# A change to a kernel

A Trainium2 kernel in raw Bass. Each change is traced through the code before it is run; then its result is given, and at the end why.

## The inputs

From the reference program:

~~~python
D_MODEL = 1024
BATCH = 1
SEQ = 512
DEPTH = 1
DN_HEADS = 4
DN_HEAD_DIM = 128
DN_WIDTH = DN_HEADS * DN_HEAD_DIM
DN_CONV = 5
DN_CHUNK = 64
N_DIR = 2
SWA_Q_HEADS = 8
SWA_KV_HEADS = 2
SWA_HEAD_DIM = 64
SWA_WIDTH = SWA_Q_HEADS * SWA_HEAD_DIM
SWA_KV_WIDTH = SWA_KV_HEADS * SWA_HEAD_DIM
WINDOW = 128
BLOCK = 128
ROPE_THETA = 10000.0
EPS = 1e-6
MIX_WIDTH = DN_WIDTH + SWA_WIDTH
SPLITS = (DN_WIDTH, DN_WIDTH, DN_WIDTH, DN_WIDTH, N_DIR * DN_HEADS, N_DIR * DN_HEADS,
          SWA_WIDTH, SWA_KV_WIDTH, SWA_KV_WIDTH, SWA_WIDTH)
IN_WIDTH = 4 * DN_WIDTH + 2 * N_DIR * DN_HEADS + 2 * SWA_WIDTH + 2 * SWA_KV_WIDTH
MIX_WIDTH_2 = D_MODEL
ATT_WIDTH = MIX_WIDTH_2 // 2
GMLP_WIDTH = MIX_WIDTH_2 - ATT_WIDTH
ATT_HEAD_DIM = 64
N_ATT_HEADS = ATT_WIDTH // ATT_HEAD_DIM
N_GMLP_GROUPS = 8
GMLP_GROUP_DIM = GMLP_WIDTH // N_GMLP_GROUPS
CHUNK = 128
Q_BLOCK = 128
D_FF = 2816
CONV_WIDTH = 3
Q_END = ATT_WIDTH
K_END = 2 * ATT_WIDTH
V_END = 3 * ATT_WIDTH
def setup_inputs(seed=0):
    out = dict(first_inputs(seed))
    for name, value in second_inputs(seed + 1).items():
        if name != "x":
            out[name + "_2"] = value
    return out
def setup_inputs(seed=0):
    import zlib
    import numpy as np
    out = dict(_drawn_inputs(seed))
    spreads = {}
    factors = {'norm_w': 3.627,
     'dn_out_norm_w': 5.81,
     'swa_q_norm_w': 8.0,
     'swa_k_norm_w': 8.0,
     'swa_sinks': 8.0,
     'norm_mix_g_2': 3.922,
     'gmlp_norm_g_2': 31.745,
     'norm_ffn_g_2': 13.064,
     'conv_b_2': 27.709,
     'norm_final_g_2': 21.596,
     'b_spatial_2': 4.2,
     'b_forget_2': 3.957}
    for name, (base, spread) in spreads.items():
        noise = np.random.default_rng([zlib.crc32(name.encode()), seed]).standard_normal(out[name].shape)
        drawn = base * np.exp(spread * noise) if base else spread * noise
        out[name] = __import__('jax').numpy.asarray(drawn.astype(out[name].dtype))
    for name, factor in factors.items():
        out[name] = (out[name] * factor).astype(out[name].dtype)
    return out
~~~

## The kernel

This version passes the check below. Parts that the changes do not touch are left out, as marked.

~~~python
import math
import numpy as np
import concourse.bass as bass
from concourse import mybir
F32 = mybir.dt.float32
F32R = mybir.dt.float32r
BF16 = mybir.dt.bfloat16
ALU = mybir.AluOpType
ACT = mybir.ActivationFunctionType
AX = mybir.AxisListType
KB = 1024
BASE = 16512
# ... lines 13 to 15 left out
T = 512
# ... lines 17 to 21 left out
def unit_plan():
    plan = []
    tok1 = [("w_in", range(k, k + 2), cols, sum(w for _, w in cols)) for cols in P1_TOK for k in range(0, 8, 2)]
    plan += tok1[:8]
    for c in P1_CH:
        plan.append(("w_in", range(8), [c], 128))
    plan += tok1[8:]
    for n in range(2):
        for k in MIX_K:
# ... lines 31 to 37 stand in the diff
        for k in range(0, 8, 2):
            plan.append(("w_out_2", range(k, k + 2), [(n * 512, 512)], 512))
    for j in range(22):
        for half in range(2):
            plan.append(("w_up_2", range(8), [(half * 2816 + j * 128, 128)], 128))
    for k in range(22):
        plan.append(("w_down_2", range(k, k + 1), [(0, 1024)], 1024))
    return plan
def pack_weights(mats):
    parts = []
    for name, ks, cols, width in unit_plan():
        m = mats[name]
        u = np.zeros((128, len(ks), width), np.float32)
# ... lines 51 to 57 stand in the diff
CF = {}
_at = 0
for _name, _w in (("ident", 128), ("triU", 128), ("triL", 128), ("SL", 128), ("SU", 128), ("ones", 128),
                  ("LM", 14 * 128), ("cos", 256), ("sin", 256)):
    CF[_name] = (_at, _w)
    _at += _w
NCF = _at
def const_tile():
# ... lines 66 to 68 left out
    put = lambda name, v: c.__setitem__((slice(None), slice(CF[name][0], CF[name][0] + CF[name][1])), v)
# ... lines 70 to 76 left out
    for d in range(2):
        for lvl in range(7):
            s = 1 << lvl
            a, b = (i, j) if d == 0 else (j, i)
            lm.append(((a // (2 * s) == b // (2 * s)) & ((a // s) % 2 == 0) & ((b // s) % 2 == 1)) | (i == j))
# ... lines 82 to 86 left out
    tok = lambda a: a.reshape(4, 128, 64).transpose(1, 0, 2).reshape(128, 256)
    put("cos", tok(np.concatenate([cos, cos], axis=1)))
    put("sin", tok(np.concatenate([-sin, sin], axis=1)))
# ... lines 90 to 99 left out
PP = {"norm_w": (0, 8), "dn_conv_w": (24, 60),
      "conv_w_2": (84, 132), "conv_b_2": (216, 44), "b_spatial_2": (260, 8), "b_forget_2": (268, 1)}
NPP = 272
# ... lines 103 to 107 left out
    def then_inc(self, sem, n):
        return self
# ... lines 110 to 117 left out
    def up(self, key):
        self.n += 1
        assert self.value.setdefault(key, self.n) == self.n, (self.sem.name, key)
        return self.sem
    def at(self, key):
        return self.sem, self.value.get(key, 1)
# ... lines 124 to 126 left out
    def wait_ge(self, sem, value):
        if self.seen.get(sem.name, 0) < value:
            self.seen[sem.name] = value
            self.e.wait_ge(sem, value)
class Ring:
    def __init__(self, emptied, held, at):
        self.emptied, self.held, self.at = emptied, held, at
# ... lines 134 to 141 left out
        self.at[key] = (b, self.emptied[b])
# ... lines 143 to 147 left out
def program(nc, x, xt, wflat, cfd, ppd, prd, wsd, tbd, seld, out):
    psum = [nc.alloc_psum_tensor(f"bank{i}", [128, 512], F32) for i in range(8)]
    def sb(name, shape, dt, kb):
        return nc.alloc_sbuf_tensor_at(name, shape, dt, offset=BASE + int(round(kb * KB)))
    NS = 4
    RAW = [sb(f"raw{i}", [128, 1024], F32, 4 * i) for i in range(NS)]
    WH = [sb(f"wh{i}", [128, 1024], F32R, 16 + 4 * i) for i in range(NS)]
# ... lines 155 to 180 left out
    def pp(name, i=0, n=1, parts=128):
        a, _ = PP[name]
        return PT_[0:parts, a + i:a + i + n]
# ... lines 184 to 187 left out
    XH = zb("xh", [128, 8, 512], F32R, 0)
    XL = zb("xl", [128, 8, 512], F32R, 16)
# ... lines 190 to 228 left out
        at = dict(zip(("XF", "DD", "MR", "DT"), at))
# ... lines 230 to 246 left out
    WS = sb("ws", [128, 8, 128], F32, C0 + 3)
    TB = sb("tb", [128, 896], F32, C0 + 7)
# ... lines 249 to 256 left out
    VG = zb("vg", [128, 4, 512], F32, 96)
    ATT = zb("att", [128, 4, 512], F32, 104)
    SELF = zb("self", [96, 1024], F32, 112)
    LF = zb("lf", [8, 512], F32, 116)
    LG = zb("lg", [8, 512], F32, 118)
    VSQ = [zb(f"vsq{i}", [128, 512], F32, 88 + 2 * i) for i in range(2)]
    PTH = zb("pth", [128, 5, 384], F32R, 112)
    PTL = zb("ptl", [128, 5, 384], F32R, 118.5)
# ... lines 265 to 283 left out
    s_w = [sem(f"s_w{i}") for i in range(NS)]
# ... lines 285 to 291 left out
    w_hi, w_lo, dense = mark("w_hi"), mark("w_lo"), mark("dense")
    norm_a, norm_v, norm_p = mark("norm_a"), mark("norm_v"), mark("norm_p")
    turned, x_hi, x_lo = mark("turned"), mark("x_hi"), mark("x_lo")
    conv_a, conv_v, conv_s = mark("conv_a"), mark("conv_v"), mark("conv_s")
    qk_p, qk_a, qk_v, qk_g = mark("qk_p"), mark("qk_a"), mark("qk_v"), mark("qk_g")
    tok_p, tok_a = mark("tok_p"), mark("tok_a")
    gate_p, gate_a, gate_v = mark("gate_p"), mark("gate_a"), mark("gate_v")
    rope_p, rope_a, rope_v, rope_g = mark("rope_p"), mark("rope_a"), mark("rope_v"), mark("rope_g")
    proj = mark("proj")
# ... lines 301 to 305 left out
    fg_p, fg_a, fg_v = mark("fg_p"), mark("fg_a"), mark("fg_v")
    fa_p, fa_a, fa_v, fa_g = mark("fa_p"), mark("fa_a"), mark("fa_v"), mark("fa_g")
    qk_hi, qk_lo, v_lo = mark("qk_hi"), mark("qk_lo"), mark("v_lo")
    gm_p, gm_a, gm_v, gm_g = mark("gm_p"), mark("gm_a"), mark("gm_v"), mark("gm_g")
    ffn_a, ffn_v, act_hi, act_lo = mark("ffn_a"), mark("ffn_v"), mark("act_hi"), mark("act_lo")
    fin_a, fin_v, fin_g = mark("fin_a"), mark("fin_v"), mark("fin_g")
    plan = unit_plan()
# ... lines 313 to 317 left out
    U_Z, U_OUT, U_V2, U_F, U_VG, U_U2, U_OUT2, U_UP, U_DOWN = 24, 28, 36, 40, 45, 53, 57, 65, 109
# ... lines 319 to 330 left out
    BANK = {}
# ... lines 332 to 334 left out
    do = lambda *a: ORDER.append(a)
# ... lines 336 to 348 left out
    def split(which, tb, half):
# ... lines 350 to 352 left out
        for _ in range(n):
# ... lines 354 to 359 left out
    def tok(u0, which, ks, n, by):
        for tb in range(4):
# ... lines 362 to 376 left out
    for tb in range(4):
# ... lines 378 to 381 left out
        for tb in range(4):
# ... lines 383 to 413 left out
        for tb in range(4):
# ... lines 415 to 418 left out
        for tb in range(4):
# ... lines 420 to 503 left out
        for tb in range(4):
# ... lines 505 to 584 left out
        for tb in range(4):
# ... lines 586 to 623 left out
    for tb in (1, 2, 0, 3):
        split("m1", tb, 0)
    while step(go):
        pass
    def out_last(i, u0, src, which, ks):
        for tb in range(4):
            G.take(("tok", u0, tb), (resid, (u0, tb)), True)
        w_ahead(u0 + 2)
        do("last0", u0, src, ks)
        w_ahead(u0 + 3)
        for tb in range(4):
            do("last", u0, tb, src, ks)
# ... lines 636 to 640 left out
            G.let_go(("tok", u0, tb))
            if tb > 1:
                split(which, tb - 2, 0)
                split(which, tb - 2, 1)
# ... lines 645 to 648 left out
    def late(which, tb):
        split(which, tb, 0)
        split(which, tb, 1)
    out_last(1, U_OUT + 4, "m1", "n1", SLOTM)
    do("gain", 2)
    do("fa_const")
    for tb in range(4):
        G.take(("tok", U_V2, tb), (v_lo, (tb, 1)), True)
    w_ahead(U_V2 + 2)
    do("tok_a", U_V2, 0, "n1", SLOT0, 512)
    late("n1", 2)
    do("tok_a", U_V2, 1, "n1", SLOT0, 512)
    late("n1", 3)
    w_ahead(U_V2 + 3)
    for tb in (2, 3):
        for i in range(2):
            do("tok_b", U_V2, i, "n1", SLOT0, 512, tb)
    for i in (2, 3):
        w_ahead(U_V2 + i + 2)
        do("tok", U_V2, i, "n1", SLOT0, 512)
    for tb in range(4):
# ... lines 670 to 676 stand in the diff
        for n in range(6):
            if n < 4:
                do("gm_sq", n)
            if n > 1:
                do("gm_sum", n - 2)
            yield
        do("gm_root")
        yield
        do("gm_rec")
        for n in range(6):
            yield
            if n < 4:
                do("gm_gain", n)
            if n > 1:
                do("gm_norm", n - 2)
    def gm_units():
        for g in range(8):
# ... lines 694 to 700 stand in the diff
    gg = gmlp()
    def qk_units(j):
        for what in range(2):
            u = U_QK2[j] + what
            w_ahead(u + 2)
            G.take(("ch", u), (qk_lo, ("k" if what else "q", j)))
            for part in range(4):
                do("ch_part", u, "n1", part)
# ... lines 709 to 713 left out
    def tok_parts(u0, name):
        for tb in range(4):
            G.take(("tok", u0, tb), (proj, (name, tb)))
        for i in range(4):
            w_ahead(u0 + i + 2)
            for tb in range(4):
                do("tok_b", u0, i, "n1", SLOT0, 512, tb)
# ... lines 721 to 723 left out
    for n, _ in enumerate(in_turn(qk_units(0), qk_units(1))):
        if n == 3:
            G.take("cum_a", (fg_a, "lt"))
            do("cum_a")
        if n == 7:
            G.take("cum_b", (fg_v, "c"))
# ... lines 730 to 732 left out
        if n == 13:
            for b in FA_S + (FA_T, FA_O):
                BANK[("fa", b)] = (b, emptied[b])
            assert BANK[("ch", U_QK2[1] + 1)][0] not in FA_S + (FA_T, FA_O)
# ... lines 737 to 762 left out
    for tb in range(4):
# ... lines 764 to 776 left out
    for tb in range(4):
# ... lines 778 to 816 left out
    for tb in range(4):
# ... lines 818 to 820 left out
    def x_at(X, which, tb, half):
        slot = slot_of[which]
        a, d_ = slot[half * 4], slot[half * 4 + 2]
        ts = slice(tb * 128, (tb + 1) * 128)
# ... lines 825 to 840 left out
    def sync_engine(e):
        on = On(e)
        def load(u):
            on.wait_ge(*w_lo.at(u - NS)) if u >= NS else None
# ... lines 845 to 847 left out
            e.dma_start(RAW[u % NS][:, 0:widths[u]], src).then_inc(s_w[u % NS], 16)
# ... lines 849 to 855 left out
        def begin():
            load_xt(0)
            e.dma_start(RAW[0][:, 512:1024], unit0[:, 512:1024]).then_inc(s_w[0], 16)
# ... lines 859 to 878 left out
        def b2_load():
# ... lines 880 to 887 left out
            e.dma_start(WS[:], wsd).then_inc(s_b2, 16)
# ... lines 889 to 902 left out
            on.wait_ge(*fin_v.at(("out", tb, 1)))
            e.dma_start(ov[:, tb, 512:1024], OUT[:, tb, 512:1024]).then_inc(s_out[1], 16)
        def end():
            on.wait_ge(s_out[0], 64)
            on.wait_ge(s_out[1], 64)
        return dict(begin=begin, load=load, x_again=x_again, b2_load=b2_load, twice=twice, gain=gain, finish=finish, end=end)
    def pool_engine(e):
        on = On(e)
# ... lines 911 to 916 stand in the diff
            cols = slice(k * 512, (k + 1) * 512)
            e.tensor_tensor(WL[0][:, cols], RAW[0][:, cols], WH[0][:, cols].bitcast(F32), ALU.subtract).then_inc(
                w_lo.up(0 if k else "first"), 1)
        def qexp(j):
            if j % 2 == 0:
                on.wait_ge(*qk_a.at(("exp", j)))
                e.tensor_tensor(QK[:, j, :], QK[:, j, :], SL8[j][:], ALU.mult).then_inc(qk_g.up(j), 1)
        def rope_sq(tb):
# ... lines 925 to 934 left out
        def inv_decay(cb, d):
# ... lines 936 to 938 left out
            if cb in (1, 2):
                on.wait_ge(*dense.at((U_Z + 1, 3)))
# ... lines 941 to 948 left out
        def inv_m(cb):
            for d in range(2):
                mp = h3(MP[cb][:, d, :])
                on.wait_ge(*inv_v.at(("m0", cb, d)))
                e.tensor_tensor(mp, mp, bc4(cf("ident")), ALU.add).then_inc(inv_g.up(("m", cb, d)), 1)
# ... lines 954 to 965 left out
        def scan_keys(d, r):
# ... lines 967 to 973 left out
            on.wait_ge(*tok_a.at(("k", cb)))
            on.wait_ge(*tok_a.at(("v", cb)))
# ... lines 976 to 994 left out
        def gm_sq(n):
            on.wait_ge(*proj.at(("vg", n)))
            on.wait_ge(*fg_v.at("lo"))
            if n > 1:
                on.wait_ge(*gm_v.at(("ss", n - 2)))
            e.tensor_tensor(VSQ[n % 2][:], VG[:, n, :], VG[:, n, :], ALU.mult).then_inc(gm_g.up(("sq", n)), 1)
        def gm_gain(tb):
            on.wait_ge(*gm_v.at(("ss", 3)))
            on.wait_ge(s_params, 32)
            e.tensor_tensor(VG[:, tb, :], VG[:, tb, :], pr("gmlp_norm_g_2"), ALU.mult).then_inc(gm_g.up(("gain", tb)), 1)
# ... lines 1005 to 1009 left out
        return dict(finish=finish, prep=prep, prep_half=prep_half, qexp=qexp, rope_sq=rope_sq, inv_decay=inv_decay, inv_m=inv_m, inv_mt=inv_turn_mask, z_gain=z_gain, swa_o=swa_o,
                    scan_keys=scan_keys, gm_w=gm_w, gm_sq=gm_sq, gm_gain=gm_gain, fa_norm=fa_norm)
    def scalar_engine(e):
        on = On(e)
        def act(out_, in_, f, up, **k):
            return e.activation(out_, in_, f, **k).then_inc(up, 1)
        def begin():
            e.dma_start(RAW[0][:, 0:512], unit0[:, 0:512]).then_inc(s_w_first, 16)
# ... lines 1018 to 1032 left out
        def prep(u):
            n = widths[u]
            on.wait_ge(*in_w(u))
            if u >= NS:
                on.wait_ge(*dense.at(USED[u - NS]))
# ... lines 1038 to 1050 left out
        def split(which, tb, half):
# ... lines 1052 to 1057 left out
            else:
                on.wait_ge(*dense.at({"n1": (U_OUT + 7, tb), "m2": (U_U2 + 3, 3), "n2": (U_OUT2 + 7, tb)}[which]))
# ... lines 1060 to 1071 left out
        def qsum(j):
# ... lines 1073 to 1079 left out
        def to_tok(what, cb):
# ... lines 1081 to 1106 left out
        def rope_t(i):
            b, _ = BANK[("rope", i)]
            on.wait_ge(*rope_p.at(i))
            on.wait_ge(*(tok_p.at(("v", 3)) if i == 4 else w_lo.at(U_Z + 2 + i // 2)))
# ... lines 1111 to 1117 left out
        def tok(u0, i, which, ks, n):
# ... lines 1119 to 1122 left out
        def tok_end(u0, tb):
            b, _ = BANK[("tok", u0, tb)]
            on.wait_ge(*dense.at((u0 + 3, tb)))
# ... lines 1126 to 1149 left out
        def inv_m(cb):
            for d in range(2):
                on.wait_ge(*inv_g.at(("m", cb, d)))
                act(WORK[cb]["MR"][d][:], MP[cb][:, d, :], ACT.Copy, inv_a.up(("mr", cb, d)))
        def inv_turn(cb):
            for d in range(2):
                b, _ = BANK[("inv", cb, "dd", 0, d)]
                on.wait_ge(*inv_p.at(("dd", cb, 0, d)))
                act(WORK[cb]["DD"][d][:], psum[b][:, :], ACT.Copy, inv_a.up(("dd", cb, 0, d)))
        def inv_d(cb, lvl):
            W = WORK[cb]
            for d in range(2):
                b, _ = BANK[("inv", cb, "dt", lvl, d)]
                on.wait_ge(*inv_p.at(("dt", cb, lvl, d)))
                act(W["DT"][d][:], psum[b][:, :], ACT.Copy, inv_a.up(("dt", cb, lvl, d)))
            b, _ = BANK[("inv", cb, "dd", lvl, 1)]
            on.wait_ge(*inv_p.at(("dd", cb, lvl, 1)))
            act(W["DD"][1][:], psum[b][:, :], ACT.Copy, inv_a.up(("dd", cb, lvl, 1)))
# ... lines 1168 to 1175 left out
        def swa_t(n):
            if n % 2:
# ... lines 1178 to 1181 left out
                act(PMT[n % 2][:, 0:nk], psum[6][:, 0:nk], ACT.Copy, swa_a.up(("pt", n)))
# ... lines 1183 to 1187 left out
        def scan_keys(d, r):
            if r:
# ... lines 1190 to 1192 left out
                act(SCAN[d]["NW"][:], psum[b][:, :], ACT.Copy, scan_a.up(("nw", d, r)), scale=-1.0)
        def scan_vn(d, r):
# ... lines 1195 to 1199 left out
            act(SCAN[d]["VN"][:], psum[b][:, :], ACT.Copy, scan_a.up(("vn", d, r)))
        def scan_o(d, r):
            if o_first(d, r):
                b, _ = BANK[("av", d, r)]
                on.wait_ge(*scan_p.at(("av", d, r)))
                act(O[:, chunk(d, r), :], psum[b][:, :], ACT.Copy, scan_a.up(("o0", d, r)))
        def dn_sq(cb):
            on.wait_ge(*scan_v.at(o_last(cb)))
            for h in range(4):
                act(OT[:, h * 128:(h + 1) * 128], O[:, cb, h * 128:(h + 1) * 128], ACT.Square, dn_a.up(("sq", cb, h)),
                    accum_out=RO[:, cb, h:h + 1])
# ... lines 1211 to 1216 stand in the diff
            act(LG[:], LG[:], ACT.Ln, fg_a.up("ln"), bias=1.0)
        def cum_a():
            b, _ = BANK["cum_a"]
            on.wait_ge(*fg_p.at("lt"))
            act(LT[:].rearrange("p t h -> p (t h)"), psum[b][:, 0:32], ACT.Copy, fg_a.up("lt"))
        def gelu(u0, tb):
            name, X = ("u2", U2) if u0 == U_U2 else ("vg", VG)
            b, _ = BANK[("tok", u0, tb)]
            on.wait_ge(*dense.at((u0 + 3, tb)))
            if u0 == U_U2:
                on.wait_ge(*gm_v.at(("ss", 3)))
            act(X[:, tb, :], psum[b][:, :], ACT.Gelu_apprx_tanh, proj.up((name, tb)))
        def qk2(j, what):
            u = U_QK2[j] + what
            b, _ = BANK[("ch", u)]
            on.wait_ge(*dense.at((u, 0)))
# ... lines 1233 to 1235 left out
            for i, half in ((0, slice(0, 64)), (1, slice(64, 128))):
                act(X[j % 2][half, i, :], psum[b][half, :], ACT.Copy, qk_hi.up((name, j, i)), scale=1.0 if what else 0.125)
# ... lines 1238 to 1245 left out
        def fa_t(n):
            qb, h = 3 - n % 4, n // 4
            on.wait_ge(*fa_p.at(("t", n)))
            if n == 0:
                on.wait_ge(*fg_v.at("sel"))
            elif n % 4 == 0:
                on.wait_ge(*fa_p.at(("o", h - 1)))
            act(pt_at(PTH, qb), pt_from(n), ACT.Copy, fa_a.up(("pt", n)))
        def fa_o_(h):
            lo = slice(0, 64) if h % 2 else slice(64, 128)
            to = slice(64, 128) if h % 2 else slice(0, 64)
            on.wait_ge(*fa_p.at(("o", h)))
            act(ATT[to, h // 2, :], psum[FA_O][lo, :], ACT.Copy, fa_a.up(("o", h)))
        def fa_split(j):
            on.wait_ge(*fa_v.at(("o", 2 * j + 1)))
            on.wait_ge(*dense.at((U_U2 + 3, 3)))
            act(XH[:, j, :], ATT[:, j, :], ACT.Copy, x_hi.up(("m2", j)))
        def gm_root():
            on.wait_ge(*gm_v.at(("ss", 3)))
            act(VSS[:], VSS[:], ACT.Sqrt, gm_a.up("root"), bias=eps, scale=1.0 / 64)
        def up_post(j):
            for half, T_, c in ((0, TA, j), (1, TGG, 22 + j)):
                u = U_UP + 2 * j + half
                b, _ = BANK[("ch", u)]
                on.wait_ge(*dense.at((u, 0)))
                if j == 0:
                    on.wait_ge(*x_lo.at(("n2", 3, 1)))
                elif j > 1:
                    on.wait_ge(*ffn_v.at(("ac", j - 2)))
                act(T_[j % 2][:], psum[b][:, :], ACT.Identity, ffn_a.up((j, half)), scale=pp("conv_w_2", 88 + c), bias=pp("conv_b_2", c))
            on.wait_ge(*ffn_v.at((j, 1, 1)))
            act(TGG[j % 2][:], TGG[j % 2][:], ACT.Silu, ffn_a.up(("silu", j)))
        def a_prep(k):
            on.wait_ge(*ffn_v.at(("ac", k)))
            if k >= NA:
                on.wait_ge(*dense.at((U_DOWN + k - NA, 0)))
            else:
                on.wait_ge(*x_lo.at(("n2", 3, 1)))
            act(AH[k % NA][:], AC[:, k, :], ACT.Copy, act_hi.up(k))
        def finish(tb):
            for n in range(2):
                on.wait_ge(*fin_v.at(("h", tb, n)))
                on.wait_ge(*dense.at((U_DOWN - 1, 0)))
# ... lines 1289 to 1300 left out
        return dict(begin=begin, x_split=x_split, rms_row=rms_row, prep=prep, prep_half=prep_half, stat=stat, split=split, conv=conv, square=square, qsum=qsum, qexp=qexp, to_tok=to_tok,
                    gate1=gate1, gate2=gate2, rope_root=rope_root, rope_t=rope_t, tok=tok, tok_end=tok_end, inv_decay=inv_decay, inv_m=inv_m, inv_turn=inv_turn,
                    inv_d=inv_d, swa_s=swa_s, swa_t=swa_t, swa_o=swa_o, scan_keys=scan_keys, scan_v=scan_vn, scan_o=scan_o,
                    dn_sq=dn_sq, forget=forget, cum_a=cum_a, gelu=gelu, qk2=qk2, fa_exp=fa_exp, fa_t=fa_t, fa_o=fa_o_, fa_split=fa_split,
                    gm_root=gm_root, up_post=up_post,
                    a_prep=a_prep, finish=finish)
    def vector_engine(e):
        on = On(e)
        def tt(out_, a, b, op, up):
            return e.tensor_tensor(out_, a, b, op).then_inc(up, 1)
        def ts(out_, a, s1, s2, op0, up, *op1):
            return e.tensor_scalar(out_, a, s1, s2, op0, *op1).then_inc(up, 1)
        def stt(out_, a, s, b, op0, op1, up):
            return e.scalar_tensor_tensor(out_, a, s, b, op0, op1).then_inc(up, 1)
        def begin():
# ... lines 1316 to 1329 left out
        def split(which, tb, half):
# ... lines 1331 to 1343 left out
        def conv_rms(j):
            p = psum[BANK[("ch", U_CH + j)][0]]
            on.wait_ge(*norm_a.at("rb"))
            on.wait_ge(*dense.at((U_CH + j, 0)))
            tt(p[:, :], p[:, :], RB[:], ALU.mult, conv_v.up((j, 0)))
        def conv(j):
# ... lines 1350 to 1352 left out
            for n, i in enumerate((0, 1, 3, 4)):
                lo, hi, sh = max(0, 2 - i), min(T, T + 2 - i), i - 2
# ... lines 1355 to 1400 left out
        def rope_sq(tb):
            on.wait_ge(*rope_g.at(("sq", tb)))
            e.tensor_reduce(SSQ[:, tb, :], (R1, R2)[tb % 2][:].rearrange("p (h d) -> p h d", d=64), AX.X, ALU.add).then_inc(
# ... lines 1404 to 1439 left out
        def inv_decay(cb, d):
# ... lines 1441 to 1443 left out
            if cb in (1, 2):
                on.wait_ge(*dense.at((U_Z, 3)))
            tt(h3(WORK[cb]["EE"][d][:]), h3(psum[b][:, :]), b4r(NGC[:, d, cb, :]), ALU.add, inv_v.up(("ee0", cb, d)))
        def inv_kq(cb):
            b, _ = BANK[("inv", cb, "q")]
            on.wait_ge(*inv_p.at(("q", cb)))
            on.wait_ge(*dense.at((U_Z + 3, 3)))
# ... lines 1451 to 1516 left out
        def scan_o(d, r):
            cb = chunk(d, r)
            W = SCAN[d]
            col = lambda t_, h: t_[:, d, cb, h:h + 1]
            if r < 3:
# ... lines 1522 to 1528 left out
                for h in range(4):
                    up = scan_v.up(("s", d, r) if h == 3 else ("s", d, r, h))
                    if r:
                        stt(hs(W["S"], h), hs(W["S"], h), col(EL, h), hs(psum[b], h), ALU.mult, ALU.add, up)
                    else:
                        e.tensor_copy(hs(W["S"], h), hs(psum[b], h)).then_inc(up, 1)
            o = O[:, cb, :]
            if not o_first(d, r):
# ... lines 1537 to 1539 left out
                tt(o, o, psum[b][:, :], ALU.add, scan_v.up(("o0", d, r)))
            if r:
# ... lines 1542 to 1544 left out
                for h in range(4):
                    stt(hs(o, h), hs(psum[b], h), col(EG, h), hs(o, h), ALU.mult, ALU.add,
                        scan_v.up(("o", d, r) if h == 3 else ("o", d, r, h)))
        def dn_mul(cb):
# ... lines 1549 to 1553 left out
            for h in range(4):
                c = slice(h * 128, (h + 1) * 128)
                stt(MIX[:, cb, c], O[:, cb, c], RO[:, cb, h:h + 1], MIX[:, cb, c], ALU.mult, ALU.mult,
                    dn_v.up(("mix", cb) if h == 3 else ("mix", cb, h)))
        def add_h(u0, tb, n, key):
            b, _ = BANK[("tok", u0, tb)]
            hv = H[:, tb, n * 512:(n + 1) * 512]
            on.wait_ge(*dense.at(key))
            on.wait_ge(s_xagain, 16)
            tt(hv, hv, psum[b][:, :], ALU.add, resid.up((u0, tb)))
        def tok(u0, i, which, ks, n):
# ... lines 1565 to 1567 left out
            if i == 3 and u0 == U_V2:
                for tb in range(4):
                    p4 = psum[BANK[("tok", u0, tb)][0]][:, :].rearrange("p (h g d) -> p h g d", g=2, d=64)
                    v4 = VV[:, tb].rearrange("p (h g) n -> p h g n", g=2)
                    on.wait_ge(*proj.at(("v2h", tb)))
                    tt(v4[:, :, 0, 64:128], p4[:, :, 0], v4[:, :, 0, 0:64].bitcast(F32), ALU.subtract, v_lo.up((tb, 0)))
                    tt(v4[:, :, 1, 0:64], p4[:, :, 1], v4[:, :, 1, 64:128].bitcast(F32), ALU.subtract, v_lo.up((tb, 1)))
        def resid_(u0, tb, n):
            add_h(u0, tb, n, (u0 + 3, tb))
        def fa_const():
            on.wait_ge(*rope_v.at(("qo", 3)))
            e.memset(C3[:], 0.0).then_inc(fg_v.up("c3"), 1)
# ... lines 1580 to 1586 stand in the diff
            ts(LF[:], LF[:], 0.0, None, ALU.min, fg_v.up("neg"))
            on.wait_ge(*fg_v.at("neg"))
            on.wait_ge(*fg_a.at("ln"))
            tt(LF[:], LF[:], LG[:], ALU.subtract, fg_v.up("lf"))
        def cum_b():
            b, _ = BANK["cum_b"]
            hi, mid, lo = C3[0:8, :], C3[32:40, :], C3[64:72, :]
            on.wait_ge(*fg_p.at("c"))
            e.tensor_copy(LF[:], psum[b][0:8, :]).then_inc(fg_v.up("c"), 1)
            on.wait_ge(*fg_v.at("c"))
            e.tensor_copy(hi, LF[:]).then_inc(fg_v.up("hi"), 1)
            on.wait_ge(*fg_v.at("hi"))
            tt(LG[:], LF[:], hi, ALU.subtract, fg_v.up("d1"))
            on.wait_ge(*fg_v.at("d1"))
            e.tensor_copy(mid, LG[:]).then_inc(fg_v.up("mid"), 1)
            on.wait_ge(*fg_v.at("mid"))
            e.tensor_copy(LF[:], mid).then_inc(fg_v.up("mid32"), 1)
            on.wait_ge(*fg_v.at("mid32"))
            tt(LG[:], LG[:], LF[:], ALU.subtract, fg_v.up("d2"))
            on.wait_ge(*fg_v.at("d2"))
            e.tensor_copy(lo, LG[:]).then_inc(fg_v.up("lo"), 1)
            on.wait_ge(s_b2, 48)
            e.tensor_copy(SEL[:].rearrange("p h n -> p (h n)"), SELF[:]).then_inc(fg_v.up("sel"), 1)
        def qk2(j, what):
            b, _ = BANK[("ch", U_QK2[j] + what)]
# ... lines 1612 to 1614 left out
            if what == 0:
                q = QS[j % 2]
                on.wait_ge(*qk_hi.at(("q", j, 0)))
                stt(q[64:128, 0, :], top, 0.125, q[0:64, 0, :].bitcast(F32), ALU.mult, ALU.subtract, qk_lo.up(("q", j, 0)))
                on.wait_ge(*qk_hi.at(("q", j, 1)))
                stt(q[0:64, 1, :], bot, 0.125, q[64:128, 1, :].bitcast(F32), ALU.mult, ALU.subtract, qk_lo.up(("q", j)))
            else:
                k, l = KH2[j % 2], KL2[j % 2]
                on.wait_ge(*qk_hi.at(("k", j, 0)))
                tt(l[0:64, 0, :], top, k[0:64, 0, :].bitcast(F32), ALU.subtract, qk_lo.up(("k", j, 0)))
                on.wait_ge(*qk_hi.at(("k", j, 1)))
                tt(l[64:128, 1, :], bot, k[64:128, 1, :].bitcast(F32), ALU.subtract, qk_lo.up(("k", j)))
# ... lines 1627 to 1635 left out
        def fa_t(n):
# ... lines 1637 to 1640 left out
            tt(pt_at(PTL, qb), pt_from(n), pt_at(PTH, qb).bitcast(F32), ALU.subtract, fa_v.up(("pt", n)))
        def fa_o_(h):
            to = slice(64, 128) if h % 2 else slice(0, 64)
            a = ATT[to, h // 2, :]
            on.wait_ge(*fa_a.at(("o", h)))
            tt(a, psum[FA_O][to, :], a, ALU.add, fa_v.up(("o", h)))
        def fa_split(j):
            on.wait_ge(*x_hi.at(("m2", j)))
            tt(XL[:, j, :], ATT[:, j, :], XH[:, j, :].bitcast(F32), ALU.subtract, x_lo.up(("m2", j)))
        def gm_sum(n):
            on.wait_ge(*gm_g.at(("sq", n)))
            e.tensor_reduce(VSS[:, n, :], VSQ[n % 2][:].rearrange("p (g n) -> p g n", g=8), AX.X, ALU.add).then_inc(gm_v.up(("ss", n)), 1)
        def gm_rec():
            on.wait_ge(*gm_a.at("root"))
            e.reciprocal(VSS[:], VSS[:]).then_inc(gm_v.up("r"), 1)
        def gm_norm(tb):
            v8 = VG[:, tb, :].rearrange("p (g n) -> p g n", g=8)
            on.wait_ge(*gm_v.at("r"))
            on.wait_ge(*gm_g.at(("gain", tb)))
            tt(v8, v8, VSS[:, tb, :].unsqueeze(2).broadcast_to([128, 8, 64]), ALU.mult, gm_v.up(("vg", tb)))
        def gm(g):
            b, _ = BANK[("gm", g)]
            o = psum[b][:, (g % 2) * 256:(g % 2) * 256 + 256]
            on.wait_ge(*gm_p.at(g))
            on.wait_ge(*proj.at(("u2", 3)))
            u = U2[:, :, g * 64:(g + 1) * 64]
            stt(u, o.rearrange("p (t n) -> p t n", t=4), pp("b_spatial_2", g), u, ALU.add, ALU.mult, gm_v.up(("m", g)))
        def up_post(j):
            for half, T_, c in ((0, TA, j), (1, TGG, 22 + j)):
                b, _ = BANK[("ch", U_UP + 2 * j + half)]
                dst = T_[j % 2]
                on.wait_ge(*ffn_a.at((j, half)))
                for i in range(2):
                    sh = 2 - i
                    if i:
                        on.wait_ge(*ffn_v.at((j, half, 0)))
                    stt(dst[:, sh:T], psum[b][:, 0:T - sh], pp("conv_w_2", i * 44 + c), dst[:, sh:T], ALU.mult, ALU.add,
# ... lines 1678 to 1680 left out
        def a_prep(k):
            on.wait_ge(*act_hi.at(k))
            tt(AL[k % NA][:], AC[:, k, :], AH[k % NA][:].bitcast(F32), ALU.subtract, act_lo.up(k))
        def finish(tb):
            for n in range(2):
                b, _ = BANK[("down", 2 * tb + n)]
                hv = H[:, tb, n * 512:(n + 1) * 512]
                on.wait_ge(*dense.at((NU - 1, 2 * tb + n)))
                tt(hv, hv, psum[b][:, :], ALU.add, fin_v.up(("h", tb, n)))
            rr = SF[:, tb, 2:3]
            on.wait_ge(*fin_a.at(("sq", tb, 1)))
            tt(rr, SF[:, tb, 0:1], SF[:, tb, 1:2], ALU.add, fin_v.up(("ss", tb)))
# ... lines 1693 to 1696 left out
            for n in range(tb // 3, 2):
                c = slice(n * 512, (n + 1) * 512)
                stt(OUT[:, tb, c], H[:, tb, c], rr, GAIN[:, c], ALU.mult, ALU.mult, fin_v.up(("out", tb, n)))
        return dict(begin=begin, x_split=x_split, conv_rms=conv_rms, scale=scale, split=split, masks=masks, conv=conv, qexp=qexp, gate1=gate1, gate2=gate2, rope_sq=rope_sq,
                    rope_root=rope_root, rope_scale=rope_scale, rope=rope, rope_t=rope_t, inv_decay=inv_decay, inv_kq=inv_kq, inv_m=inv_m,
                    inv_mt=inv_mt, inv_x=inv_x, inv_d=inv_d, inv_x7=inv_x7, inv_t=inv_t, swa_s=swa_s, swa_t=swa_t, swa_o=swa_o,
                    scan_o=scan_o, dn_mul=dn_mul, tok=tok, resid=resid_, fa_const=fa_const, forget=forget, cum_b=cum_b, qk2=qk2, fa_s=fa_s,
                    fa_norm=fa_norm, fa_t=fa_t, fa_o=fa_o_, fa_split=fa_split, gm_sum=gm_sum, gm_rec=gm_rec, gm_norm=gm_norm, gm=gm, up_post=up_post, a_prep=a_prep,
                    finish=finish)
    def tensor_engine(e):
        on = On(e)
        def mm(o, l, r_, start, stop, part=False):
            return e.matmul(o, l, r_, start=start, stop=stop, skip_group_check=part)
        def mm3(o, lh, ll, rh, rl, start, stop):
            mm(o, lh, rh, start, False)
            mm(o, lh, rl, False, False)
            return mm(o, ll, rh, False, stop)
        def tr(o, in_):
            return e.transpose(o, in_, cf("ident")[0:in_.shape[0], 0:in_.shape[0]])
        def bank(key):
            b, before = BANK[key]
            if before:
                on.wait_ge(*before[0].at(before[1]))
            return psum[b]
        def split(which, tb, half):
            src = {"m1": MIX, "n1": XS2, "m2": U2, "n2": XS3}[which]
            ready = {"n1": (norm_v, ("xs", 1, tb)), "n2": (norm_v, ("xs", 2, tb)),
                     "m1": (swa_g, tb) if half else (dn_v, ("mix", tb)), "m2": (gm_v, ("m", 7))}[which]
            on.wait_ge(s_ident, 16)
            on.wait_ge(*ready[0].at(ready[1]))
            p = bank((which, tb, half))
# ... lines 1728 to 1731 left out
        def rms_row():
            p = bank("rb")
# ... lines 1734 to 1738 left out
        def x_ready(which, tb, k):
            return ("n0", k) if which == "n0" else (which, tb, k // 4)
        def ch(u, which, halves):
            p = bank(("ch", u))
            on.wait_ge(*w_lo.at(u))
            n = T // halves
            for half in range(halves):
                tsl = slice(half * n, (half + 1) * n)
                for k in range(8):
                    for tb in range(half * 4 // halves, (half + 1) * 4 // halves):
# ... lines 1749 to 1754 stand in the diff
            on.wait_ge(*w_lo.at(u))
            for k in (2 * part, 2 * part + 1):
                for tb in range(4):
                    on.wait_ge(*x_lo.at(x_ready(which, tb, k)))
                c = slice(k * 128, (k + 1) * 128)
                t = mm3(p[:, :], WH[u % NS][:, c], WL[u % NS][:, c], XH[:, k, :], XL[:, k, :], k == 0, k == 7)
            if part == 3:
                t.then_inc(dense.up((u, 0)), 1)
        def part(u0, i, tb, which, ks, n):
            u = u0 + i
            first, last = i == 0, i == 3
            slot = slot_of[which]
            tsl = slice(tb * 128, (tb + 1) * 128)
            if first:
                p = bank(("tok", u0, tb))
            else:
                p = psum[BANK[("tok", u0, tb)][0]]
            on.wait_ge(*w_lo.at(u))
            for k in range(2):
                c = slice(k * n, (k + 1) * n)
                on.wait_ge(*x_lo.at(("m2", ks[i] + k) if which == "m2" and ks[i] < 4 else x_ready(which, tb, ks[i] + k)))
                s = slot[ks[i] + k]
                t = mm3(p[:, 0:n], XH[:, s, tsl], XL[:, s, tsl], WH[u % NS][:, c], WL[u % NS][:, c], first and k == 0, last and k == 1)
            t.then_inc(dense.up((u, tb)), 1)
        def tok(u0, i, which, ks, n):
            for tb in range(4):
                part(u0, i, tb, which, ks, n)
        def begin():
            on.wait_ge(*const_set.at("zero"))
            for _ in range(3):
                mm(psum[7][:, :], ZERO[:, 0:128], ZERO[:], True, True)
        def tok_first():
            for k in range(2):
                on.wait_ge(*w_lo.at(0 if k else "first"))
                on.wait_ge(*x_lo.at(("n0", k)))
                c = slice(k * 512, (k + 1) * 512)
                for tb in range(4):
                    p = psum[BANK[("tok", 0, tb)][0]]
                    tsl = slice(tb * 128, (tb + 1) * 128)
                    t = mm3(p[:, :], XH[:, k, tsl], XL[:, k, tsl], WH[0][:, c], WL[0][:, c], k == 0, False)
                    if k:
                        t.then_inc(dense.up((0, tb)), 1)
        def tok_a(u0, i, which, ks, n):
            part(u0, i, 0, which, ks, n)
            part(u0, i, 1, which, ks, n)
        def tok_b(u0, i, which, ks, n, tb):
            part(u0, i, tb, which, ks, n)
        def last0(u0, which, ks):
            for tb in range(4):
                part(u0, 0, tb, which, ks, 512)
        def last(u0, tb, which, ks):
            for i in (1, 2, 3):
                part(u0, i, tb, which, ks, 512)
        def pair(half, u):
            tsl = slice(half * 256, half * 256 + 256)
            p = bank(("ch", u))
            on.wait_ge(*w_lo.at(u))
            for k in range(8):
                for tb in (2 * half, 2 * half + 1):
                    on.wait_ge(*x_lo.at(("n2", tb, k // 4)))
                c = slice(k * 128, (k + 1) * 128)
                t = mm3(p[:, tsl], WH[u % NS][:, c], WL[u % NS][:, c], XH[:, k, tsl], XL[:, k, tsl], k == 0, k == 7)
            if half:
                t.then_inc(dense.up((u, 0)), 1)
        def qsum(j):
# ... lines 1820 to 1822 left out
            mm(p[:, :], cf("ones"), SL8[j][:], True, True).then_inc(qk_p.up(j), 1)
        def to_tok(what, cb):
# ... lines 1825 to 1833 left out
        def gate2():
# ... lines 1835 to 1839 left out
            mm(p[:, 32:64], cf("ones"), GG[:].rearrange("p d c h -> p (d c h)"), True, True).then_inc(gate_p.up("sum"), 1)
# ... lines 1841 to 1921 left out
        def swa_s(n):
# ... lines 1923 to 1928 left out
            else:
                p = bank(("swa", 5))
                on.wait_ge(*rope_v.at(("lo", 4, 1)))
# ... lines 1932 to 1986 left out
        def scan_o(d, r):
# ... lines 1988 to 2005 left out
            for h in range(4):
                t = mm(hs(p, h), AT[cb][:, d, h * 128:(h + 1) * 128], hs(W["VN"], h), True, True)
            t.then_inc(scan_p.up(("av", d, r)), 1)
        def cum_a():
            p = bank("cum_a")
            on.wait_ge(*fg_v.at("lf"))
            for tb in range(4):
                t = tr(p[:, tb * 8:(tb + 1) * 8], LF[:, tb * 128:(tb + 1) * 128])
            t.then_inc(fg_p.up("lt"), 1)
        def cum_b():
            p = bank("cum_b")
            on.wait_ge(*fg_a.at("lt"))
            on.wait_ge(s_b2, 48)
            for tb in range(4):
                n0 = tb * 128
                t = mm(p[0:8, n0:512], LT[:, tb, :], TB[:, 384:896 - n0], tb == 0, True, tb > 0)
            t.then_inc(fg_p.up("c"), 1)
        def fa_s(n):
# ... lines 2024 to 2027 left out
            if n < 2:
                bank(("fa", FA_S[n]))
                on.wait_ge(*fg_v.at("sel"))
# ... lines 2031 to 2037 left out
            mm(p[:, 0:nk], q, KH2[j][:, i, 0:nk], True, False)
            mm(p[:, 0:nk], q, KL2[j][:, i, 0:nk], False, False)
            mm(p[:, 0:nk], SEL[:, h, :], C3[:, 0:nk], False, True)
            mm(p[:, nk - 128:nk], IDb[:], NUb[:], False, True, True).then_inc(fa_p.up(("s", n)), 1)
        def fa_t(n):
# ... lines 2043 to 2045 left out
            else:
                bank(("fa", FA_T))
# ... lines 2048 to 2051 left out
        def fa_o_(h):
            p = psum[FA_O]
            if h == 0:
                bank(("fa", FA_O))
# ... lines 2056 to 2058 left out
            on.wait_ge(*fa_v.at(("pt", 4 * h + 3)))
            hi, lo = (t_[:].rearrange("p k n -> p (k n)") for t_ in (PTH, PTL))
            for k in range(4):
                c = slice(k * 512, k * 512 + (4 - k) * 128)
                mm(p[:, k * 128:512], VV[:, k, h, :], hi[:, c], k == 0, False, k > 0)
                t = mm(p[:, k * 128:512], VV[:, k, h, :], lo[:, c], False, True, k > 0)
            t.then_inc(fa_p.up(("o", h)), 1)
        def gm(g):
            p = bank(("gm", g))
            o = p[:, (g % 2) * 256:(g % 2) * 256 + 256]
            on.wait_ge(*gm_v.at(("vg", 3)))
            on.wait_ge(*gm_g.at(("w", 1)))
            mm(o, WS[:, g, :], VG[:, :, g * 64:(g + 1) * 64], True, True).then_inc(gm_p.up(g), 1)
        def down_mm(k, i):
            tb, n = i // 2, i % 2
            u = U_DOWN + k
            tsl = slice(tb * 128, (tb + 1) * 128)
            c = slice(n * 512, (n + 1) * 512)
            p = bank(("down", i)) if k == 0 else psum[BANK[("down", i)][0]]
            on.wait_ge(*w_lo.at(u))
            on.wait_ge(*act_lo.at(k))
            return mm3(p[:, :], AH[k % NA][:, tsl], AL[k % NA][:, tsl], WH[u % NS][:, c], WL[u % NS][:, c], k == 0, k == 21)
        def down(k):
            for i in range(8):
                t = down_mm(k, i)
            t.then_inc(dense.up((U_DOWN + k, 0)), 1)
        def down_last(tb):
            if tb == 0:
                for n in range(2):
                    for k in range(18, 21):
                        down_mm(k, n)
            for n in range(2):
# ... lines 2091 to 2097 stand in the diff
    engines = (tensor_engine, scalar_engine, vector_engine, pool_engine, sync_engine)
    def run(engine, e):
        steps = engine(e)
        for name, *a in ORDER:
            if name in steps:
                steps[name](*a)
    for engine in engines:
        run(engine, Dry())
# ... lines 2106 to 2123 left out
def lay_out(a):
    mats = {k: a[k][0] for k in ("w_in", "w_out", "w_in_2", "w_out_2", "w_up_2", "w_down_2")}
    pp = np.zeros((128, NPP), np.float32)
    def put(name, v):
        at, w = PP[name]
        pp[:v.shape[0], at:at + w] = v
# ... lines 2130 to 2134 left out
    put("b_forget_2", a["b_forget_2"][0].reshape(8, 1))
# ... lines 2136 to 2138 left out
    return dict(x=x, xt=np.ascontiguousarray(x[0].T), wflat=pack_weights(mats), cf=const_tile(), pp=pp, pr=pr, ws=ws,
                tb=tri_big(), sel=sel_tile())
def kernel(**inputs):
# ... lines 2142 to 2150 left out
    program(nc, args["x"], args["xt"], args["wflat"], args["cf"], args["pp"], args["pr"], args["ws"], args["tb"], args["sel"], o)
    r = run_bass_kernel_spmd(nc, [maps], core_ids=[0])
    return r.results[0]["out_0"]
~~~

## The check

Each version is built for the chip and then run in the instruction-level simulator with its race detector on. The run must end, and the outputs must be finite and agree with the reference within bounds. A version can fail by a data race, a semaphore race, a deadlock, NaN or inf, wrong values, a read of memory that it has not written, or a refusal by the build. The simulator fills memory that was never written with NaN and refuses most reads of bytes that still belong to an earlier tile.

## Change 1, to the kernel above

~~~diff
--- before.py
+++ after.py
@@ -31,7 +31,7 @@
             plan.append(("w_out", range(k, k + 2), [(n * 512, 512)], 512))
     tok2 = [("w_in_2", range(k, k + 2), [c], 512) for c in P2_TOK for k in range(0, 8, 2)]
     plan += tok2[:4]
-    plan.append(("w_in_2", range(8), [(2560, 8)], 128))
+    plan.append(("w_in_2", range(8), [(2560, 8), (None, 24), (2560, 8)], 128))
     pair = lambda j: [("w_in_2", range(8), [P2_CH[i]], 128) for i in (j, 4 + j)]
     plan += pair(0) + pair(1) + tok2[8:] + pair(2) + pair(3) + tok2[4:8]
     for n in range(2):
@@ -51,7 +51,8 @@
         for i, k in enumerate(ks):
             at = 0
             for c, w in cols:
-                u[:, i, at:at + w] = m[k * 128:(k + 1) * 128, c:c + w]
+                if c is not None:
+                    u[:, i, at:at + w] = m[k * 128:(k + 1) * 128, c:c + w]
                 at += w
         parts.append(u.reshape(-1))
     return np.concatenate(parts)
@@ -670,7 +671,7 @@
         G.let_go(("tok", U_V2, tb))
     w_ahead(U_F + 2)
     G.take(("ch", U_F), (fg_v, "lf0"))
-    do("ch", U_F, "n1", 1)
+    do("narrow", "n1")
     do("forget")
     def gmlp():
         do("gm_w")
@@ -694,7 +695,7 @@
             if g % 2 == 0:
                 G.take(("gm", g), (gm_v, ("m", g + 1)))
             else:
-                BANK[("gm", g)] = (BANK[("gm", g - 1)][0], (gm_v, ("m", g - 1)))
+                BANK[("gm", g)] = (BANK[("gm", g - 1)][0], None)
             do("gm", g)
             yield
     FA_S, FA_T, FA_O = (4, 5), 6, 7
@@ -911,6 +912,11 @@
         def prep(u):
             n = widths[u]
             on.wait_ge(*w_hi.at(u))
+            if u == U_F:
+                lo = slice(32, 40)
+                wh, raw = (t_[:].rearrange("p (k c) -> p k c", c=128)[:, :, lo] for t_ in (WH[u % NS], RAW[u % NS]))
+                e.tensor_tensor(wh, raw, wh.bitcast(F32), ALU.subtract).then_inc(w_lo.up(u), 1)
+                return
             e.tensor_tensor(WL[u % NS][:, 0:n], RAW[u % NS][:, 0:n], WH[u % NS][:, 0:n].bitcast(F32), ALU.subtract).then_inc(w_lo.up(u), 1)
         def prep_half(k):
             on.wait_ge(*w_hi.at(0 if k else "first"))
@@ -1211,6 +1217,9 @@
             on.wait_ge(*dn_a.at(("sq", cb, 3)))
             act(RO[:, cb, :], RO[:, cb, :], ACT.Sqrt, dn_a.up(("rms", cb)), bias=eps, scale=1.0 / 128)
         def forget():
+            b, _ = BANK[("ch", U_F)]
+            on.wait_ge(*dense.at((U_F, 0)))
+            act(LG[:], psum[b][32:40, :], ACT.Copy, fg_a.up("low"))
             on.wait_ge(*fg_v.at("abs"))
             act(LG[:], LG[:], ACT.Exp, fg_a.up("exp"), scale=-1.0)
             on.wait_ge(*fg_a.at("exp"))
@@ -1580,7 +1589,8 @@
         def forget():
             b, _ = BANK[("ch", U_F)]
             on.wait_ge(*dense.at((U_F, 0)))
-            ts(LF[:], psum[b][0:8, :], pp("b_forget_2", 0, 1, 8), None, ALU.add, fg_v.up("lf0"))
+            on.wait_ge(*fg_a.at("low"))
+            stt(LF[:], psum[b][0:8, :], pp("b_forget_2", 0, 1, 8), LG[:], ALU.add, ALU.add, fg_v.up("lf0"))
             on.wait_ge(*fg_v.at("lf0"))
             stt(LG[:], LF[:], -1.0, LF[:], ALU.mult, ALU.max, fg_v.up("abs"))
             on.wait_ge(*fg_v.at("abs"))
@@ -1749,6 +1759,17 @@
                         on.wait_ge(*x_lo.at(x_ready(which, tb, k)))
                     c = slice(k * 128, (k + 1) * 128)
                     t = mm3(p[:, tsl], WH[u % NS][:, c], WL[u % NS][:, c], XH[:, k, tsl], XL[:, k, tsl], k == 0, k == 7)
+            t.then_inc(dense.up((u, 0)), 1)
+        def narrow(which):
+            u = U_F
+            p = bank(("ch", u))
+            on.wait_ge(*w_lo.at(u))
+            for k in range(8):
+                for tb in range(4):
+                    on.wait_ge(*x_lo.at(x_ready(which, tb, k)))
+                c = slice(k * 128, (k + 1) * 128)
+                mm(p[:, :], WH[u % NS][:, c], XH[:, k, :], k == 0, False)
+                t = mm(p[:, :], WH[u % NS][:, c], XL[:, k, :], False, k == 7)
             t.then_inc(dense.up((u, 0)), 1)
         def ch_part(u, which, part):
             p = bank(("ch", u)) if part == 0 else psum[BANK[("ch", u)][0]]
@@ -2091,7 +2112,7 @@
                 for k in range(18 if tb else 21, 22):
                     t = down_mm(k, 2 * tb + n)
                 t.then_inc(dense.up((NU - 1, 2 * tb + n)), 1)
-        return dict(begin=begin, split=split, ch=ch, ch_part=ch_part, tok=tok, tok_first=tok_first, tok_a=tok_a, tok_b=tok_b, last0=last0, last=last, pair=pair, qsum=qsum, to_tok=to_tok,
+        return dict(begin=begin, split=split, ch=ch, narrow=narrow, ch_part=ch_part, tok=tok, tok_first=tok_first, tok_a=tok_a, tok_b=tok_b, last0=last0, last=last, pair=pair, qsum=qsum, to_tok=to_tok,
                     gate2=gate2, rope_t=rope_t, inv_decay=inv_decay, inv_kq=inv_kq, inv_mt=inv_mt, inv_x=inv_x, inv_turn=inv_turn, rms_row=rms_row,
                     inv_d=inv_d, inv_x7=inv_x7, inv_t=inv_t, swa_s=swa_s, swa_t=swa_t, swa_o=swa_o, scan_keys=scan_keys, scan_v=scan_vn,
                     scan_o=scan_o, cum_a=cum_a, cum_b=cum_b, fa_s=fa_s, fa_t=fa_t, fa_o=fa_o_, gm=gm, down=down, down_last=down_last)
~~~

### Trace

1. The hunks, in the diff's order.
- `unit_plan`: unit U_F gets columns `(2560, 8), (None, 24), (2560, 8)`, width still 128.
- `pack_weights`: skips the copy when `c is None`.
- ORDER: `do("ch", U_F, "n1", 1)` becomes `do("narrow", "n1")`.
- `gm_units`: for odd g the bank entry's wait `(gm_v, ("m", g - 1))` becomes `None`.
- Pool `prep`: for U_F, writes WH columns 32 to 39 of each k block instead of WL.
- Scalar `forget`: a new copy of PSUM rows 32 to 39 into LG, key `"low"` on `fg_a`.
- Vector `forget`: `ts` becomes `stt`, adding LG after a wait on `"low"`.
- Tensor: new `narrow`, two matmuls per k, and its name in the dict.

2. Packing. The unit is `np.zeros((128, len(ks), width))` with 8 k blocks of 128. The first trip copies 8 columns to 0:8, the second advances `at` to 32, the third copies the same 8 columns to 32:40. The total is 40, below 128, and columns 40 to 127 stay zero. The flat size is still 128·8·128, so offsets do not move. Lines 313 to 317, some of which derive from `plan`, are left out; no printed line there uses the column start.

3. Pool `prep` for U_F = 40, slot 40 % 4 = 0. It waits `w_hi.at(40)`, so the scalar engine has filled WH[0]. The view is [128, 8, 128] cut to [128, 8, 8]. Output and second input are the same bytes at the same pattern, so each element is read before its own replacement; both inputs are SBUF, which GpSimd may touch. Result: columns 0:8 hold hi, 32:40 hold w − hi. Does another reader see columns 32:40 half done? `narrow` waits `w_lo.at(u)`, which this instruction raises. Is WH[0] free of unit 36's readers? Scalar `prep` waits `dense.at(USED[u - NS])` before `w_hi`, so the Pool write is behind it. RAW[0] is reloaded only after `w_lo.at(u - NS)`, still raised by this instruction.

4. WL[0] keeps unit 36's data. Would anything read it for U_F? `narrow` names only `WH[u % NS]`, `XH`, `XL`. Unit 44 rewrites WL[0] in the ordinary branch. No stale read.

5. `narrow`. First trip k=0: `mm(..., WH, XH, True, False)`, then `WH, XL, False, False`; middle trip k=4 has False, False on both; last trip k=7: the second has stop True. Output [128, 512] fp32 is exactly one bank. Rows 0:8 sum hi·(XH+XL); rows 32:40 sum lo·(XH+XL). Their sum is the old three products plus lo·lo, so the value is at least as exact. `dense.up((U_F, 0))` is the same key as `ch` used, raised once because `ch` no longer runs for U_F.

6. Scalar `forget`. `act(LG[:], psum[b][32:40, :], ...)` reads 8 rows beginning at a quadrant start and writes 8 rows at partition 0; ScalarE may read PSUM, and `fa_o_` similarly moves 64 rows across partitions. It waits `dense.at((U_F, 0))`. Is LG, at 118 KiB in its zone, still in use? The old first write to LG was the vector `abs`, after the same `dense`. The users of those bytes that are printed, PTH and PTL, start after `fg_v.at("sel")`, later. Earlier tenants are among the omitted lines; `narrow` waits `x_lo` of every n1 part, which comes late enough that no conflict can be shown.

7. Vector `forget`. It waits `dense` and `fg_a.at("low")`. `stt` has one PSUM input and one SBUF tensor, so the single-PSUM-input limit holds, and LG is written before it is read. LF = psum + bias + LG. Next `stt` rewrites LG after waiting `lf0`, so the read of LG is finished. The scalar Exp waits `abs`. The bank goes back on `lf0`, which follows both readers. Scalar and vector reads of that bank are ordered by `"low"`. Could it deadlock? Scalar `forget` waits only on PE, whose `narrow` does not need either `forget`; no cycle.

8. `gm_units`. Even g takes a bank, to be emptied by `("m", g + 1)`. Odd g shares it: `o = p[:, (g % 2) * 256:...]`. For g=0 the output is columns 0:256, for g=1 columns 256:512, both [128 rows], 1 KiB each, one 2 KiB bank. Before, `bank(("gm", 1))` waited `gm_v ("m", 0)`. Now `before` is None and `if before:` skips the wait.

9. What else could hold gm(1) behind the vector read of gm(0)? PE `gm` waits `gm_v ("vg", 3)` and `gm_g ("w", 1)`; both were already met for g=0. The vector `gm(0)` waits `gm_p.at(0)` and `proj ("u2", 3)`, then reads columns 0:256 of the bank and raises `("m", 0)`. PE gm(1) may write columns 256:512 meanwhile. The same holds for g=3 against ("m", 2), and last for g=7 against ("m", 6).

10. Are disjoint columns enough? The bytes do not overlap, and the start flag of gm(1) clears only bits, so values of gm(0) would stand. But the Trainium skill's PSUM page states that a TensorE write and a VectorE read in one bank and quadrant collide even at disjoint columns, with an error and wrong reads. All four quadrants are shared here. So the pair needs ordering.

11. Could other steps between the two order them? After each `do("gm", g)` there is a `yield`, so attention steps may be interleaved, and a PE wait on a later `fa_v` increment from the same vector queue could stand behind ("m", g − 1). The consuming loop, in lines 764 to 776, is left out, so this cannot be settled. It would have to hold for all four odd g. The printed `gm` carries no such wait, and the removed one was the only explicit edge for this bank.

12. Weighing. The narrow-unit path closes: values, bank release and key counts agree. The fault is the missing edge for odd g: a matmul into a bank that the vector engine may be reading. It is a PSUM bank conflict, certain in the printed lines unless the unseen interleaving orders every pair. The forecast is a data race, with a pass left possible through that interleaving.

Verdict before the run: it fails with a data race (chance of passing: 35 in 100).

### Result

The version failed with a data race.

~~~text
PsumBankConflict: PSUM bank conflict (core 0): DVE READ(bank2) and the earlier PE WRITE(bank2) both use PSUM bank 2, partitions 0-31, and nothing orders them: the earlier instruction is PE instruction #3032 and engine DVE is only synchronized with PE instructions through #3031.
Prior Instruction I-7701 :  PE Matmult out=[dt.float32@bank2_set+256:[[512, 128], [1, 256]]] in=[dt.float32@vg_224_set+64:[[2048, 128], [512, 4], [1, 64]], dt.float32@ws_211_set+128:[[1024, 128], [1, 128]]] start_tensor_calc=True stop_tensor_calc=True tile_size=(128, 128) tile_position=(0, 0)  update:S[gm_p]++1
Current Instruction I-3199 : DVE TensorScalarPtr wait:S[proj]>=40 out=[dt.float32@u2_223_set:[[2048, 128], [512, 4], [1, 64]]] in=[dt.float32@bank2_set:[[512, 128], [1, 256]], dt.float32@pparams_62_set+260:[[272, 128], [1, 1]], dt.float32@u2_223_set:[[2048, 128], [512, 4], [1, 64]]] op0=AluOpType.add reverse0=False op1=AluOpType.mult reverse1=False apply_transpose=False is_tensor_scalar_addr=False is_scalar_tensor_tensor=True is_tensor_tensor_scan=False negate_second_output=False  update:S[gm_v]++1
~~~

## Trying a fix

Steps 8 to 10 found this. PE #3032, writing bank2 from column 256, is `gm(1)`; the DVE read is vector `gm(0)`, ordered only after PE #3031. The `None` for odd g removed the edge. The repair restores the wait on `("m", g - 1)`.

~~~diff
--- before.py
+++ after.py
@@ -696,5 +696,5 @@
                 G.take(("gm", g), (gm_v, ("m", g + 1)))
             else:
-                BANK[("gm", g)] = (BANK[("gm", g - 1)][0], None)
+                BANK[("gm", g)] = (BANK[("gm", g - 1)][0], (gm_v, ("m", g - 1)))
             do("gm", g)
             yield
~~~

Each odd `gm` on PE again waits until the vector engine has finished with the shared bank, for g = 1, 3, 5 and 7. No vector `gm(g - 1)` waits for `gm(g)`, so the edge closes no cycle, and no count changes. The narrow unit stays. Its remaining risks are earlier tenants of LG's bytes in left-out lines, and values the first run may not have reached; its printed order and arithmetic hold. Chance of passing: 90 in 100.

The patched version passed the check.

The run confirms that the restored wait removes the conflict and that the narrow unit's order and values hold in the simulator; the patched version was not run on a chip. The patch cures the fault: each odd `gm` matmul again follows the vector read of the other half of its bank. It gives up that hunk of the change, and with it the overlap between the two. The other hunks stand, tested only together.

## Why change 1 failed

Two engines on one bank and quadrant need an order, whatever the columns; the message and the Trainium skill's PSUM page both give this rule. Before the change, the bank entry of each odd g carried that order, and `bank` turned it into a wait.

A chip would be harmed if the two overlapped: the PSUM page measured error 1004 and wrong reads for this pairing at disjoint columns. Not run on a chip.

The trace in hindsight. The verdict before the first run was right. Steps 8 to 10 decided it: the dropped wait, the shared bank, and the page's rule about disjoint columns. Step 7 is false in "Scalar `forget` waits only on PE": it also has `on.wait_ge(*fg_v.at("abs"))` and `on.wait_ge(*fg_a.at("exp"))`. There is still no cycle, since the copy raising `"low"` precedes the wait on `"abs"`. Step 6 rested on left-out lines for the earlier tenants of LG. Step 11 left the interleaving open; the message settles it for `gm(0)` against `gm(1)`, while the other three pairs were not reported. The patched version leaves the narrow unit as the change made it and passes in the simulator, which bears out the closures of steps 2 to 7 there.

To carry over. When a change drops a wait between two engines that touch the same PSUM bank and quadrant, here a matmul and a vector read, look for another order between those accesses, since disjoint columns do not suffice.
